# A change to a kernel

A Trainium2 kernel in raw Bass. Each change is traced through the code before it is run; then its result is given, and at the end why.

## The inputs

From the reference program:

~~~python
D_MODEL = 1024
BATCH = 1
SEQ = 256
DEPTH = 2
GRID_W = 64
NA_HEADS = 8
NA_HEAD_DIM = 64
NA_WIDTH = NA_HEADS * NA_HEAD_DIM
NA_WIN_R = 8
NA_WIN_C = 16
DA_HEADS = 4
DA_HEAD_DIM = 64
DA_V_DIM = 2 * DA_HEAD_DIM
DA_WIDTH = DA_HEADS * DA_V_DIM
MIX_WIDTH = NA_WIDTH + DA_WIDTH
IN_COLS = 4 * NA_WIDTH + 4 * DA_WIDTH
Q_BLOCK = 128
T5_BUCKETS = 32
T5_MAX_EXACT = 8
T5_MAX_DIST = 128
NORM_EPS = 1e-6
SUBLN_EPS = 1e-5
N_A_LAYERS = DEPTH // 2
N_B_LAYERS = DEPTH - N_A_LAYERS
POOL_WINDOWS = (2, 4, 8, 16)
N_POOL_GROUPS = len(POOL_WINDOWS)
POOL_GROUP = D_MODEL // N_POOL_GROUPS
HEAD_DIM = 128
N_HEADS = D_MODEL // HEAD_DIM
MOBA_BLOCK = 256
MOBA_TOPK = 3
Q_CHUNK = 64
D_FF = ((8 * D_MODEL // 3 + 255) // 256) * 256
ROPE_THETA = 10000.0
EPS = 1e-6
N_SUBLAYERS = 3
N_MOD = 3 * N_SUBLAYERS
MACARON_WEIGHT = 0.5
_drawn_inputs = setup_inputs
def setup_inputs(seed=0):
    out = dict(first_inputs(seed))
    for name, value in second_inputs(seed + 1).items():
        if name != "x":
            out[name + "_2"] = value
    return out
def setup_inputs(seed=0):
    import zlib
    import numpy as np
    out = dict(_drawn_inputs(seed))
    spreads = {}
    factors = {'norm_g': 5.13,
     'na_rpb': 4.675,
     'subln_g': 8.0,
     'final_g': 4.998,
     'kv_norm_2': 5.571,
     'k_norm_2': 8.0,
     'q_norm_2': 8.0}
    for name, (base, spread) in spreads.items():
        noise = np.random.default_rng([zlib.crc32(name.encode()), seed]).standard_normal(out[name].shape)
        drawn = base * np.exp(spread * noise) if base else spread * noise
        out[name] = __import__('jax').numpy.asarray(drawn.astype(out[name].dtype))
    for name, factor in factors.items():
        out[name] = (out[name] * factor).astype(out[name].dtype)
    return out
~~~

## The kernel

This version passes the check below. Parts that the changes do not touch are left out, as marked.

~~~python
import math
from contextlib import ExitStack
import numpy as np
import concourse.bass as bass
from concourse import mybir
ALU = mybir.AluOpType
ACT = mybir.ActivationFunctionType
AX = mybir.AxisListType
F32 = mybir.dt.float32
F32R = mybir.dt.float32r
P = 128
D = 1024
T = 256
NT = T // P
KC = D // P
DEPTH = 2
HEADS_NA, DH_NA = 8, 64
HEADS_DA, DV_DA = 4, 128
GRID_W, WIN_R, WIN_C = 64, 8, 16
DFF = 2816
GC = 256
NG = DFF // GC
NH, DH = 8, 128
UNIT = 2048
LOW_PIECE = 512
RAW, RING = 6, 4
BIASES = 2
EPS, SUB_EPS = 1e-6, 1e-5
NEG = -1e30
N_VEC = 20
QUIET = (("pool", ("up", 0, 1)), ("kv", ("up", 1, 0)))
# ... lines 32 to 38 stand in the diff
POOL_UP_FIRST = {(0, 0): (1, 2), (0, 1): (1, 2)}
POOL_KV = (0, 3)
POOL_OUT = (0, 1)
POOL_Q = (0,)
POOL_O = (0, 1, 2)
POOL_DOWN = (1, 3, 5, 7)
JOB_BANKS = (4, 5, 6)
ADA_BANK = 7
W_IN_ORDER = (2048, 2560, 3072, 0, 512, 1024, 3584, 1536)
IN_GROUPS = (("q", "b"), ("k", "b"), ("v", "b"), ("q", "a"), ("k", "a"), ("v", "a"), ("g", "b"), ("g", "a"))
class Signals:
    def __init__(self, ctx, nc, known):
        self.ctx, self.nc, self.known = ctx, nc, known
        self.sems, self.count, self.seen = {}, {}, {}
    def sem(self, kind):
        if kind not in self.sems:
            self.sems[kind] = self.ctx.enter_context(self.nc.semaphore(kind))
        return self.sems[kind]
    def inc(self, kind, *key):
        self.count[kind] = self.count.get(kind, 0) + 1
        assert (kind, key) not in self.seen, (kind, key)
        self.seen[kind, key] = self.count[kind]
        return self.sem(kind), 1
    def same(self, kind, key, other, other_key):
        self.seen[kind, key] = (other, self.seen[other, other_key])
    def at(self, kind, *key):
        assert not self.known or (kind, key) in self.known, (kind, key)
        value = self.known.get((kind, key), 1)
        if isinstance(value, tuple):
            kind, value = value
        return self.sem(kind), value
class Banks:
    def __init__(self, known):
        self.known, self.given = known, {}
    def __getitem__(self, key):
        return self.known.get(key, 0)
    def __setitem__(self, key, bank):
        self.given[key] = bank
def weight_units(w_in, w_out, ffn_in, ffn_out, pool_w, w_kv, w_q, w_o):
    units, first = [], {}
    def column_groups(name, w, groups):
        first[name] = len(units)
        for cols in groups:
            for k in range(0, KC, 4):
                for_rows = w[k * P:(k + 4) * P, :].rearrange("(k p) n -> p k n", p=P)
                units.append([for_rows[:, :, a:b] for a, b in cols])
    def row_pairs(name, w, from_row=0):
        first[name] = len(units)
        n = w.shape[0] // P
        for k in [(i + from_row) % n for i in range(0, n, 2)]:
            units.append([w[k * P:(k + 2) * P, :].rearrange("(k p) n -> p k n", p=P)])
# ... lines 90 to 97 left out
    first["pool"] = len(units)
    units.append([pool_w[0].rearrange("g (k p) n -> p (g k) n", p=P)])
# ... lines 100 to 105 left out
    return units, first
# ... lines 107 to 119 left out
def program(nc, known, x_in, w_in, w_out, ffn_in, ffn_out, pool_w, w_kv, w_q, w_o, ada_w, kv_ada_w,
            norm_cols, ada_b_cols, c_cols, na_bias, t5_bias, lam_rows, sub_cols, qk_rows,
            pool_cols, rope, causal, window_weights, identity, out):
    units, first = weight_units(w_in, w_out, ffn_in, ffn_out, pool_w, w_kv, w_q, w_o)
    NU = len(units)
    vec_src = ([(ada_w[0], i * D) for i in range(9)] + [(kv_ada_w, 0), (kv_ada_w, D)]
               + [(ada_w[1], i * D) for i in range(9)])
    HALF_SLOTS = KC // 2
# ... lines 128 to 137 left out
    share = np.cumsum(load) / load.sum()
# ... lines 139 to 155 left out
        for a, b, wait in ((*QUIET[0], 3), (*QUIET[1], 1), (("up", 0, 0), ("up", 0, 0), 3)):
# ... lines 157 to 170 left out
    with ExitStack() as ctx:
        S = Signals(ctx, nc, known.get("signals", {}))
        job_bank, acc_bank = Banks(known.get("jobs", {})), Banks(known.get("accs", {}))
        def sb(name, shape, dt=F32, where=None):
            return (where or ctx).enter_context(nc.sbuf_tensor(name, shape, dt))
        with ExitStack() as in_place:
            raw = sb("raw", [P, RAW, UNIT], where=in_place)
        w_lo = sb("w_lo", [P, RAW, UNIT], F32R)
        w_hi = sb("w_hi", [P, RING, UNIT], F32R)
# ... lines 180 to 190 left out
        ccol = sb("ccol", [P, 3, KC])
        subc = sb("subc", [P, DEPTH, KC])
        poolc = sb("poolc", [P, KC])
        lamr = sb("lamr", [P, DEPTH, 4, DH_NA])
        lamt = sb("lamt", [P, DEPTH, 8])
        stat = sb("stat", [P, 64])
        minus_half = sb("minus_half", [P, 2 * NH])
        qk_norm = sb("qk_norm", [P, 2, DH])
        trig = sb("trig", [P, NT, 2, DH // 2])
        q_scale = sb("q_scale", [P, NT, NH])
        trig_w = sb("trig_w", [P, 2, NT, 4, DH // 2])
        pool_gate = trig_w.rearrange("p w t i d -> p (w t i d)")
        qk_stage = hn[:, :, 0:512]
        ffn_tanh = hn[:, 0, 0:512].rearrange("p (t c) -> p t c", t=NT)
        ffn_gate = hn[:, 0, 512:1024].rearrange("p (t c) -> p t c", t=NT)
        ffn_act = hn[:, 1, :].rearrange("p (r t c) -> p r t c", r=2, t=NT)
        with ExitStack() as one:
            qT = {b: sb(f"q{b}T", [P, 4, T], where=one) for b in "ab"}
            kT = {b: sb(f"k{b}T", [P, 4, T], where=one) for b in "ab"}
            vv = {b: sb(f"v{b}", [P, NT, 512], where=one) for b in "ab"}
            gg = {b: sb(f"g{b}", [P, NT, 512], where=one) for b in "ab"}
            lg1 = sb("lg1", [P, 2, NT, T], where=one)
            pr1 = sb("pr1", [P, 4, NT, T], where=one)
            pT1 = sb("pT1", [P, 2, NT, T], where=one)
            bias1 = sb("bias1", [P, BIASES, NT, T], where=one)
            yn_hi = sb("yn_hi", [P, 4, T], F32R, one)
            yn_lo = sb("yn_lo", [P, 4, T], F32R, one)
        with ExitStack() as early:
            pool_rows = sb("pool_rows", [P, 2, D], where=early)
            bands = sb("bands", [P, 4, 3, P], where=early)
        kvT = sb("kvT", [P, NH, T])
        kvv = sb("kvv", [P, NT, D])
        with ExitStack() as two:
            a_hi = sb("a_hi", [P, DFF // P, T], F32R, two)
            a_lo = sb("a_lo", [P, DFF // P, T], F32R, two)
        with ExitStack() as three:
            x_hat01 = sb("x_hat01", [P, NT, D], where=three)
        with ExitStack() as four:
            q2T = sb("q2T", [P, NH, T], where=four)
            qk = sb("qk", [P, NT, D], where=four)
            rot = sb("rot", [P, NT, D], where=four)
            pr2 = sb("pr2", [P, 2, 2 * 512], where=four)
            pT2 = sb("pT2", [P, 2, 2 * 512], where=four)
            mask = sb("mask", [P, 3 * P], where=four)
            cross = sb("cross", [P, 512], where=four)
        ps = ctx.enter_context(nc.psum_tensor("ps", [P, 8, 512], F32))
        raw_in = [ctx.enter_context(nc.semaphore(f"raw_in{i}")) for i in range(RAW)]
        ada_in = [ctx.enter_context(nc.semaphore(f"ada_in{i}")) for i in range(ADA_RING)]
        bias_in = [ctx.enter_context(nc.semaphore(f"bias_in{i}")) for i in range(BIASES)]
        x_in_sem = [ctx.enter_context(nc.semaphore(f"x_loaded{t}")) for t in range(NT)]
        first_in = ctx.enter_context(nc.semaphore("first_constants_loaded"))
        const_in = ctx.enter_context(nc.semaphore("constants_loaded"))
        late_in = ctx.enter_context(nc.semaphore("late_constants_loaded"))
        mask_in = ctx.enter_context(nc.semaphore("mask_loaded"))
        out_sem = ctx.enter_context(nc.semaphore("out_stored"))
        first_consts = [(ident[:], identity), (gcols[:], norm_cols)]
        consts = [(bcols[:], ada_b_cols),
                  (ccol[:, 0, :], c_cols), (subc[:], sub_cols), (poolc[:], pool_cols),
                  (lamr[:], lam_rows), (qk_norm[:], qk_rows), (trig[:], rope)]
        N_FIRST, N_CONST = 16 * len(first_consts), 16 * len(consts)
        def bank(b, n=1):
            return ps[:, b:b + n, :].rearrange("p b c -> p (b c)")
        def st(i, n=1):
            return stat[:, i:i + n]
        NORMS = {"a0": (0, None), "a1": (1, None), "f00": (3, (0, 1)), "pool": (4, (3, 4)),
                 "f01": (5, (6, 7)), "kv": (9, (9, 10)), "f10": (6, (11, 12)), "moba": (7, (14, 15)),
                 "f11": (8, (17, 18))}
        pool_units = set()
        for layer in range(DEPTH):
            pool_units |= {first["in", layer] + k for k in POOL_IN}
            pool_units |= {first["out", layer] + k for k in POOL_OUT}
            for i in range(2):
                pool_units |= {first["up", layer, i] + k for k in (*POOL_UP, *POOL_UP_FIRST.get((layer, i), ()))}
                pool_units |= {first["down", layer, i] + k for k in POOL_DOWN}
        pool_units -= {first["up", 1, 0], first["in", 0]}
        pool_units |= {first["kv"] + k for k in POOL_KV} | {first["q"] + k for k in POOL_Q} | {first["pool"]}
        pool_units |= {first["o"] + k for k in POOL_O}
        shared_units = {first["kv"] + 1, first["up", 1, 1] + 1, first["q"] + 1, first["q"] + 3}
        assert not pool_units & shared_units
        Q_K_T = {6: 0, 8: 1, 17: 3, 20: 4}
        DA_SCORES, DA_DIFF, DA_PT, DA_OUT = (10, 13, 16, 19), (12, 15, 18, 21), (14, 17, 20, 23), (15, 18, 21, 24)
        NA_PAIRS = HEADS_NA // 2
        NA_SCORES, NA_PT, NA_OUT = (21, 23, 25, 27), (24, 26, 28, 30), (25, 27, 29, 31)
        GATE_AT = {"b": group_end(6), "a": group_end(7)}
        YT_AT = {29: 0, 31: 1}
        def short_work(layer, s):
            work = [("ada_reduce", half) for half in sum_step.get((layer, s - 1), [])]
            work += [("diff", h) for h in range(HEADS_DA) if DA_DIFF[h] == s]
            work += [("na_out", p) for p in range(NA_PAIRS) if NA_OUT[p] == s]
            work += [("da_out", h) for h in range(HEADS_DA) if DA_OUT[h] == s]
            work += [("na_pT", p) for p in range(NA_PAIRS) if NA_PT[p] == s]
            work += [("da_pT", h) for h in range(HEADS_DA) if DA_PT[h] == s]
            work += [("sub_mean", None)] if s == DA_OUT[-1] + 1 else []
            work += [("qkT", Q_K_T[s])] if s in Q_K_T else []
            work += [("yT", YT_AT[s])] if s in YT_AT else []
            work += [("na_scores", p) for p in range(NA_PAIRS) if NA_SCORES[p] == s]
            work += [("da_scores", h) for h in range(HEADS_DA) if DA_SCORES[h] == s]
            work += [("ada", half) for half in sum_step.get((layer, s), [])]
            return work
        def na_stat(h):
            return 4 + 4 * (h % 4)
        def mb_stat(t, c):
            return 4 + 8 * (2 * t + c)
        def mb_heads(c):
            return range(4 * c, 4 * c + 4)
        def mb_part(buf, t, c, k):
            n = P * (t + 1)
            return buf[:, c, k * n:(k + 1) * n]
        def da_stat(h, m):
            return 20 + 4 * (2 * (h % 2) + m)
        def half_of(name, half):
            if name in (("y", 0), ("y", 1)) and half == 1:
                return yn_hi[:], yn_lo[:]
            return h_hi[:, 4 * half:4 * half + 4, :], h_lo[:, 4 * half:4 * half + 4, :]
        def norm_cols_of(name):
            col, vecs = NORMS[name]
            if vecs is None:
                return gcols[:, col, :], None
            return mods[:, vecs[1], :], mods[:, vecs[0], :]
        PAIRS = ((0, 0), (1, 0), (1, 1))
        block = ctx.enter_context(nc.Block())
        @block.sync
        def _(sp):
            sp.dma_start(x[:, 0, :], x_in[0:P, :]).then_inc(x_in_sem[0], 16)
            for u in range(NU):
                if u >= RAW:
                    sp.wait_ge(*S.at("unit_used", u - RAW))
# ... lines 318 to 324 stand in the diff
                if u == 2:
                    sp.dma_start(x[:, 1, :], x_in[P:2 * P, :]).then_inc(x_in_sem[1], 16)
                if u == 3:
                    for to, src in consts:
                        sp.dma_start(to, src).then_inc(const_in, 16)
                for j in ada_at(u - 1):
                    if j >= ADA_RING:
                        sp.wait_ge(*S.at("ada_used", j - ADA_RING))
                    part, pair = divmod(j, HALF_SLOTS)
                    w, col = vec_src[part // 2]
                    col += 512 * (part % 2)
                    rows = w[2 * pair * P:(2 * pair + 2) * P, col:col + 512].rearrange("(k p) n -> p k n", p=P)
                    sp.dma_start(ada_raw[:, j % ADA_RING], rows).then_inc(ada_in[j % ADA_RING], 16)
            assert ada_after[-1] <= NU - 3
            for t in range(NT):
                sp.wait_ge(*S.at("x_ready", "end", t))
# ... lines 341 to 347 stand in the diff
        def _(pool):
            pool.memset(minus_half[:], -0.5).then_inc(*S.inc("minus_half_ready"))
            pool.wait_ge(*S.at("minus_half_ready"))
            def rsqrt(at, n, *key):
                pool.wait_ge(*S.at("mean_ready", *key))
                pool.tensor_tensor(st(at, n), st(at, n), minus_half[:, 0:n], ALU.pow).then_inc(
                    *S.inc("rsqrt_ready", *key))
            def low(u):
                if u in pool_units and not (("w_lo_pool", (u,)) in S.seen):
                    pool.wait_ge(*S.at("w_hi_ready", u))
                    for c in range(0, UNIT, LOW_PIECE):
                        piece = slice(c, c + LOW_PIECE)
                        ins = pool.tensor_tensor(w_lo[:, u % RAW, piece], raw[:, u % RAW, piece],
                                                 w_hi[:, u % RING, piece].bitcast(F32), ALU.subtract)
                    ins.then_inc(*S.inc("w_lo_pool", u))
                    S.same("w_lo_ready", (u,), "w_lo_pool", (u,))
            def low_first(u):
                if u in shared_units:
                    pool.wait_ge(*S.at("w_hi_ready", u))
                    for c in range(0, UNIT // 2, LOW_PIECE):
                        piece = slice(c, c + LOW_PIECE)
                        ins = pool.tensor_tensor(w_lo[:, u % RAW, piece], raw[:, u % RAW, piece],
                                                 w_hi[:, u % RING, piece].bitcast(F32), ALU.subtract)
                    ins.then_inc(*S.inc("w_lo_first", u))
            def link(ins):
                n = S.count.get("pool_chain", 0)
                ins.then_inc(*S.inc("pool_chain", n))
                pool.wait_ge(S.sem("pool_chain"), n + 1)
            def rope_keys(g):
                pool.wait_ge(*S.at("kv_copied", g))
                pool.wait_ge(*S.at("trig_ready"))
                for t in range(NT):
                    src = qk[:, t, g * 512:(g + 1) * 512].rearrange("p (h d) -> p h d", d=DH)
                    dst = rot[:, t, g * 512:(g + 1) * 512].rearrange("p (h d) -> p h d", d=DH)
                    half = DH // 2
                    cw1, sw2, cw2, sw1 = (trig_w[:, 1, t, i, :].unsqueeze(1).broadcast_to([P, 4, half])
                                          for i in range(4))
                    x1, x2, o1, o2 = src[:, :, 0:half], src[:, :, half:DH], dst[:, :, 0:half], dst[:, :, half:DH]
                    if t or g:
                        pool.wait_ge(*S.at("roped", "k", g if t else 0, 0 if t else 1))
                    c1, c2 = cross[:, 0:256], cross[:, 256:512]
                    c1, c2 = (c.rearrange("p (h d) -> p h d", h=4) for c in (c1, c2))
                    pool.tensor_tensor(o1, x1, cw1, ALU.mult)
                    pool.tensor_tensor(o2, x2, cw2, ALU.mult)
                    pool.tensor_tensor(c1, x1, sw1, ALU.mult)
                    link(pool.tensor_tensor(c2, x2, sw2, ALU.mult))
                    pool.tensor_tensor(o2, o2, c1, ALU.add)
# ... lines 395 to 465 left out
        def _(act):
            done = [0]
            def fill(upto):
                while done[0] <= min(upto, NU - 1):
                    u = done[0]
                    act.wait_ge(raw_in[u % RAW], raw_value(u))
                    if u >= RING:
                        act.wait_ge(*S.at("unit_used", u - RING))
                    act.activation(w_hi[:, u % RING, :], raw[:, u % RAW, :], ACT.Copy).then_inc(
                        *S.inc("w_hi_ready", u))
                    done[0] += 1
# ... lines 477 to 480 left out
            def norm_scale(name, t, into=hn):
                act.wait_ge(*S.at("rsqrt_ready", name, t))
                act.wait_ge(*S.at("squares_ready", name, t))
                act.activation(into[:, t, :], x[:, t, :], ACT.Copy, scale=st(t)).then_inc(
                    *S.inc("x_hat_ready", name, t))
            def high_part(name, t, half, kind="xT_done"):
# ... lines 487 to 489 left out
                act.activation(hi[:, :, t * P:(t + 1) * P], bank(b).rearrange("p (k c) -> p k c", k=4),
                               ACT.Copy).then_inc(*S.inc("h_hi_ready", name, t, half))
            def stage_second(name, t, scale, shift, part, kind="xT_done"):
                b = job_bank[kind, name, t, 1]
                if part == 0:
                    act.wait_ge(*S.at(kind, name, t, 1))
                for k in (2 * part, 2 * part + 1):
# ... lines 497 to 500 left out
                if part == 1:
# ... lines 502 to 512 left out
            def norm(name, last, front=norm_front):
                scale, shift = norm_cols_of(name)
                for part in front(name, 0):
                    part()
# ... lines 517 to 530 left out
            def copy_pT(into, b, width, *key):
                act.wait_ge(*S.at("pT_done", *key))
                act.activation(into, bank(b)[:, 0:width], ACT.Copy).then_inc(*S.inc("pT_ready", *key))
            def row_copy(name, into=row):
                for half in range(2):
                    b = job_bank["row", name, half]
                    act.wait_ge(*S.at("row_done", name, half))
                    act.activation(into[:, half * 512:half * 512 + 512], bank(b), ACT.Copy).then_inc(
                        *S.inc("row_ready", name, half))
            def exps(s, w, rs, *key):
                for t in range(NT):
                    ins = act.activation(pr1[:, w, t, :], lg1[:, s, t, :], ACT.Exp, bias=st(rs + 2 + t), scale=-1.0,
                                         accum_out=st(rs + t))
                ins.then_inc(*S.inc("exp_ready", *key))
            def load_bias(i):
                if i >= len(heads_one):
                    return
                layer, kind, h = heads_one[i]
                act.dma_start(bias1[:, i % BIASES], na_bias[layer, h] if kind == "na" else t5_bias[h]).then_inc(
                    bias_in[i % BIASES], 16)
            for into, src in first_consts:
                act.dma_start(into, src).then_inc(first_in, 16)
            act.wait_ge(*S.at("minus_half_ready"))
            act.activation(ccol[:, 1, 0:1], minus_half[:, 0:1], ACT.Exp).then_inc(*S.inc("tables_loaded"))
            def encoder_work(layer, s):
                for what, i in short_work(layer, s):
                    if what == "da_pT":
                        key = ("da", layer, i)
                        copy_pT(pT1[:, i % 2].rearrange("p k q -> p (k q)"), job_bank[("pT", *key)], 512, *key)
                    elif what == "na_pT":
                        for h in (2 * i, 2 * i + 1):
                            key = ("na", layer, h)
                            copy_pT(pT1[:, h % 2].rearrange("p k q -> p (k q)"), job_bank[("pT", *key)], 512, *key)
                    elif what == "da_out":
                        act.wait_ge(*S.at("out_done", "da", layer, i))
                        b = job_bank["out", "da", layer, i]
                        if i:
                            act.wait_ge(*S.at("sub_squares", layer, i - 1))
                        act.activation(hn[:, :, 512 + i * P:512 + (i + 1) * P],
                                       bank(b)[:, 0:NT * P].rearrange("p (t c) -> p t c", t=NT), ACT.Copy)
                        for t in range(NT):
                            ins = act.activation(row[:, t * P:(t + 1) * P], bank(b)[:, t * P:(t + 1) * P], ACT.Square,
                                                 scale=st(52 + NT * i + t), accum_out=st(44 + NT * i + t))
                        ins.then_inc(*S.inc("sub_squares", layer, i))
                    elif what == "yT":
                        for part in range(2):
                            stage_second(("y", layer), i, subc[:, layer, :], None, part, "yT_done")
                        high_part(("y", layer), i, 1, "yT_done")
                    elif what == "na_scores":
                        for h in (2 * i, 2 * i + 1):
                            act.wait_ge(*S.at("row_max_ready", "na", layer, h))
                            load_bias(heads_one.index((layer, "na", h)) + BIASES)
                            exps(h % 2, h % 4, na_stat(h), "na", layer, h)
                    elif what == "da_scores":
                        for m in range(2):
                            act.wait_ge(*S.at("row_max_ready", "da", layer, i, m))
                            if m:
                                load_bias(heads_one.index((layer, "da", i)) + BIASES)
# ... lines 589 to 595 stand in the diff
                high_part("a0", 0, 1)
                fill(2)
                act.wait_ge(*S.at("stat_filled"))
                act.activation(hn[:, 0, :], x[:, 0, :], ACT.Square, accum_out=st(0)).then_inc(
                    *S.inc("squares_ready", "a0", 0))
                fill(3)
                high_halves("a0", 1, scale, None)
                act.wait_ge(x_in_sem[1], 16)
                act.activation(hn[:, 1, :], x[:, 1, :], ACT.Square, accum_out=st(1)).then_inc(
                    *S.inc("squares_ready", "a0", 1))
                fill(4)
            for layer in range(DEPTH):
                u0 = first["in", layer]
                if layer == 0:
                    first_norm()
                else:
                    norm("a1", u0 - 1)
                if layer == 0:
                    act.wait_ge(const_in, N_CONST)
                    act.activation(ccol[:, 1, :], ccol[:, 0, :], ACT.Tanh, scale=0.5).then_inc(*S.inc("c_tanh"))
                    act.wait_ge(*S.at("lambda_dots"))
                    act.activation(lamt[:, :, 2:4], lamt[:, :, 0:2], ACT.Exp).then_inc(*S.inc("lambda_exp"))
                    load_bias(0)
                    load_bias(1)
                for s in range(32):
                    for g in range(8):
                        if s == group_end(g):
                            what, kind = IN_GROUPS[g]
                            act.wait_ge(*S.at("acc_done", "in", layer, g, 1))
                            b = acc_bank["in", layer, g]
                            if layer == 0:
                                act.wait_ge(*S.at("half_root_ready"))
                            def evacuate(into, fn=ACT.Copy, at=0, scale=1.0):
                                if layer:
                                    return act.activation(into, ps[:, b:b + 2, :], fn, scale=scale)
                                for t in range(NT):
                                    ins = act.activation(into[:, t, :], bank(b + t), fn, scale=st(at + t))
                                return ins
                            if what in "qk":
                                if g:
                                    act.wait_ge(*S.at("qkT_done", layer, {1: 0, 3: 1, 4: 3}[g], 1))
                                evacuate(qk_stage).then_inc(*S.inc("qk_staged", layer, g))
                            elif what == "v":
                                evacuate(vv[kind][:]).then_inc(*S.inc("v_ready", layer, kind))
                            else:
                                evacuate(gg[kind][:], ACT.Tanh, 2, 0.5).then_inc(*S.inc("gate_tanh", layer, kind))
                    encoder_work(layer, s)
# ... lines 643 to 652 left out
            def final_front(name, t):
                def stat():
                    final_stat(name, t)
                def scaled():
# ... lines 657 to 659 left out
                    act.activation(hn[:, t, :], hn[:, t, :], ACT.Copy, scale=st(2 + t)).then_inc(
# ... lines 661 to 673 left out
            def copy_kT(s):
                if s in K_T:
                    g = K_T[s]
                    for pair in range(2):
# ... lines 678 to 680 left out
                        act.activation(kvT[:, h0:h0 + 2, :].rearrange("p h c -> p (h c)"), bank(b), ACT.Copy).then_inc(
                            *S.inc("kT_ready", g, pair))
            def ffn(layer, i):
                name = ("up", layer, i)
                u0 = first[name]
                def high_act(g):
                    act.wait_ge(*S.at("actT_done", name, g))
                    b = job_bank["actT", name, g]
                    act.activation(a_hi[:, 2 * g:2 * g + 2, :].rearrange("p k c -> p (k c)"), bank(b),
                                   ACT.Copy).then_inc(*S.inc("a_hi_ready", name, g))
# ... lines 691 to 714 left out
            def pooled_high_half(t, half):
                b = job_bank["mix", t, half]
                act.wait_ge(*S.at("mix_done", t, half))
                act.activation(h_hi[:, 4 * half:4 * half + 4, t * P:(t + 1) * P],
                               bank(b).rearrange("p (k c) -> p k c", k=4), ACT.Copy).then_inc(
# ... lines 720 to 745 left out
            for s in range(16):
# ... lines 747 to 752 left out
                for g in [g for g in range(4) if group_end(g) == s]:
                    act.wait_ge(*S.at("acc_done", "kv", g, 1))
                    b = acc_bank["kv", g]
                    into = (qk if g < 2 else kvv)[:, :, (g % 2) * 512:(g % 2) * 512 + 512]
                    act.activation(into, ps[:, b:b + 2, :], ACT.Copy).then_inc(*S.inc("kv_copied", g))
# ... lines 758 to 778 left out
            def copy_q2T(t, c):
                b = job_bank["q2T", t, c]
                act.wait_ge(*S.at("q2T_done", t, c))
                act.activation(q2T[:, 4 * c:4 * c + 4, t * P:(t + 1) * P], bank(b).rearrange("p (h c) -> p h c", h=4),
                               ACT.Copy).then_inc(*S.inc("q2T_ready", t, c))
            def mb_exps(t, c, heads=range(4)):
                rs = mb_stat(t, c)
                for k in heads:
                    if t == 0 and k == 0 or t and k in (0, 2):
                        act.wait_ge(*S.at("row_max_ready", "mb", t, c, k // 2))
                    part = mb_part(pr2, t, c, k)
                    ins = act.activation(part, part, ACT.Exp, bias=st(rs + 4 + k), scale=-1.0, accum_out=st(rs + k))
# ... lines 791 to 839 left out
        def _(dve):
            done, low_done, sums_done = [0], [0], [0]
# ... lines 842 to 848 left out
                dve.tensor_reduce(mods[:, v, 4 * half:4 * half + 4], bank(b).rearrange("p (k c) -> p k c", k=4),
                                  AX.X, ALU.add).then_inc(*S.inc("ada_reduced", v, half))
                if half == 0:
                    return
                dve.wait_ge(*S.at("ada_reduced", v, half))
                m = mods[:, v, :]
                link(dve.tensor_tensor(m, m, bcols[:, v, :], ALU.add))
                i = v if v < 9 else v - 11
                scale_of = {1: 3, 4: 4, 7: 5} if v < 9 else {1: 6, 4: 7, 7: 8}
                if v in (9, 10):
                    i, scale_of = v - 9, {1: 9}
                if i in scale_of:
                    ins = dve.scalar_tensor_tensor(out=m, in0=m, scalar=1.0, in1=gcols[:, scale_of[i], :],
                                                   op0=ALU.add, op1=ALU.mult)
                elif i in (2, 8):
                    ins = dve.tensor_scalar(m, m, 1.0, 0.25, ALU.add, ALU.mult)
                elif v == 5:
                    ins = dve.scalar_tensor_tensor(out=m, in0=m, scalar=1.0, in1=poolc[:], op0=ALU.add, op1=ALU.mult)
                elif i == 5:
                    ins = dve.tensor_scalar(m, m, 1.0, None, ALU.add)
                else:
                    ins = dve.tensor_scalar(m, m, 1.0, None, ALU.mult)
                ins.then_inc(*S.inc("mod_ready", v))
                dve.wait_ge(*S.at("mod_ready", v))
            def ada(j):
                part, pair = divmod(j, HALF_SLOTS)
                dve.wait_ge(ada_in[j % ADA_RING], 16 * (j // ADA_RING + 1))
                acc = bank(ADA_BANK)
                for i in range(2):
                    k = 2 * pair + i
                    src, c = ada_raw[:, j % ADA_RING, i, :], ccol[:, 2, k:k + 1]
                    if k == 0:
                        link(dve.tensor_scalar(acc, src, c, None, ALU.mult))
                        continue
                    into = acc
                    if k == KC - 1:
                        into = ada_acc[:, part % 2, :]
                        if part >= 2:
                            dve.wait_ge(*S.at("ada_sumT_done", (part - 2) // 2, part % 2))
                    ins = dve.scalar_tensor_tensor(out=into, in0=src, scalar=c, in1=acc, op0=ALU.mult, op1=ALU.add)
                    if i == 0:
                        link(ins)
                ins.then_inc(*S.inc("ada_used", j))
                dve.wait_ge(*S.at("ada_used", j))
            def lows(upto):
                while low_done[0] <= min(upto, NU - 1):
                    u = low_done[0]
# ... lines 896 to 901 stand in the diff
                        S.same("w_lo_ready", (u,), "w_lo_dve", (u,))
                    low_done[0] += 1
            def low_second(u):
                if u in shared_units:
                    dve.wait_ge(*S.at("w_hi_ready", u))
                    piece = slice(UNIT // 2, UNIT)
                    dve.tensor_tensor(w_lo[:, u % RAW, piece], raw[:, u % RAW, piece],
                                      w_hi[:, u % RING, piece].bitcast(F32), ALU.subtract).then_inc(
                        *S.inc("w_lo_dve", u))
                    S.same("w_lo_ready", (u,), "w_lo_dve", (u,))
            def sums(upto):
                while sums_done[0] <= min(upto, NU - 1):
                    u = sums_done[0]
                    for v, half in HALVES:
                        e = sum_unit.get((v, half), NU)
                        if e + 4 == u and up_sum(e) is None:
                            reduce_vector(v, half)
                    for j in ada_at(u):
                        ada(j)
                    sums_done[0] += 1
            def fill(upto):
                while done[0] <= min(upto, NU - 1):
                    u = done[0]
                    lows(u)
                    sums(u)
                    done[0] += 1
            def norm_mean(name, t):
                dve.wait_ge(*S.at("squares_ready", name, t))
                dve.tensor_scalar(st(t), st(t), 1.0 / D, EPS, ALU.mult, ALU.add).then_inc(
                    *S.inc("mean_ready", name, t))
            def stage_first(name, t, scale, shift, kind="xT_done"):
                b = job_bank[kind, name, t, 0]
                dve.wait_ge(*S.at(kind, name, t, 0))
                both = bank(b).rearrange("p (k c) -> p k c", k=4)
                def wide(cols):
                    return cols[:, 0:4].unsqueeze(2).broadcast_to([P, 4, P])
                ins = dve.tensor_tensor(both, both, wide(scale), ALU.mult)
                if shift is not None:
                    link(ins)
                    ins = dve.tensor_tensor(both, both, wide(shift), ALU.add)
                ins.then_inc(*S.inc("staged_first", name, t))
                S.same("h_staged", (name, t, 0), "staged_first", (name, t))
            def low_part(name, t, half, kind="xT_done"):
                dve.wait_ge(*S.at("h_hi_ready", name, t, half))
                b = job_bank[kind, name, t, half]
                hi, lo = half_of(name, half)
                tok = slice(t * P, (t + 1) * P)
                dve.tensor_tensor(lo[:, :, tok], bank(b).rearrange("p (k c) -> p k c", k=4),
# ... lines 950 to 1077 left out
            def encoder_work(layer, s):
                for what, h in short_work(layer, s):
                    if what == "ada_reduce":
                        reduce_vector(*h)
                    elif what == "qkT":
                        q_or_k, kind = IN_GROUPS[h]
                        into = (qT if q_or_k == "q" else kT)[kind]
                        for pair in range(2):
                            dve.wait_ge(*S.at("qkT_done", layer, h, pair))
                            b = job_bank["qkT", layer, h, pair]
                            dve.tensor_scalar(into[:, 2 * pair:2 * pair + 2, :].rearrange("p k c -> p (k c)"), bank(b),
# ... lines 1089 to 1396 left out
            rope_queries(1, 0)
            query_mean(1, 0)
            q_factor(0, 1)
            mb_logits(0, 1)
            mb_out(0, 0)
            q_factor(1, 0)
            mb_logits(1, 0, (0, 1))
            low_part("o", 0, 0, "yT_done")
            mb_logits(1, 0, (2, 3))
            rope_queries(1, 1)
            query_mean(1, 1)
            fill(o + 3)
            mb_out(0, 1)
            low_part("o", 0, 1, "yT_done")
            q_factor(1, 1)
            mb_logits(1, 1)
            mb_out(1, 0)
            low_part("o", 1, 0, "yT_done")
            update11 = add_update(("o",), "f11", "o")
            update11(0)
            mb_out(1, 1)
            norm_mean("f11", 0)
            low_part("o", 1, 1, "yT_done")
            norm("f11", first["up", 1, 1] - 1, update11, begun=True)
            ffn(1, 1)
            update = add_update(("down", 1, 1), "end", ("down", 1, 1))
            for t in range(NT):
                update(t)
        @block.tensor
        def _(pe):
            uses, last_job = [], {b: None for b in JOB_BANKS}
            def job(kind, key, freed):
                b = next(iter(last_job))
                before = last_job.pop(b)
                if before:
                    pe.wait_ge(*S.at(*before))
                last_job[b] = freed
                job_bank[(kind, *key)] = b
                return b
            def acc_use(key, freed):
                n = len(uses)
                if n >= 2:
                    pe.wait_ge(*S.at(*uses[n - 2]))
                uses.append(freed)
                acc_bank[key] = 2 * (n % 2)
                return 2 * (n % 2)
            def half_step(u, t, nk, k_in_lhs, lhs, banks, start, stop, done=None):
                hi, lo = lhs
# ... lines 1445 to 1453 stand in the diff
                                      start=first_mm[c], stop=False)
                            first_mm[c] = False
                if u in shared_units:
                    pe.wait_ge(*S.at("w_lo_first", u))
                pe.wait_ge(*S.at("w_lo_ready", u))
                for k in range(nk):
                    for c, b in enumerate(banks):
                        ins = pe.matmul(bank(b), hi[:, k_in_lhs + k, tok], wl[:, k, c * 512:(c + 1) * 512],
                                        start=False, stop=stop and k == nk - 1)
                if done:
                    ins.then_inc(*S.inc("acc_done", *done))
                    if t == NT - 1:
                        S.same("unit_used", (u,), "acc_done", done)
                elif t == NT - 1:
                    ins.then_inc(*S.inc("unit_used", u))
            def ada_sum(v, half):
                pe.wait_ge(*S.at("ada_used", (2 * v + half) * HALF_SLOTS + HALF_SLOTS - 1))
                b = job("ada", (v, half), ("ada_reduced", v, half))
                for k in range(4):
                    ins = pe.transpose(bank(b)[:, k * P:(k + 1) * P], ada_acc[:, half, k * P:(k + 1) * P], ident[:])
                ins.then_inc(*S.inc("ada_sumT_done", v, half))
            def ada_jobs(u):
                for v, half in HALVES:
                    if sum_unit.get((v, half)) == u:
                        ada_sum(v, half)
            def lhs_wait(kinds):
                for kind in kinds:
                    pe.wait_ge(*S.at(*kind))
            def column_product(name, groups, ready, freed, after):
                u0, b = first[name if name in first else name[0]], {}
                for s, (g, t, i) in enumerate(column_steps(groups)):
                    if g not in b:
                        b[g] = acc_use((*name, g), freed(g))
                    if g == 0:
                        lhs_wait(ready(t, (i,)))
                    half_step(u0 + 2 * g + i, t, 4, 4 * i, (h_hi, h_lo), [b[g] + t], i == 0, i == 1,
                              done=(*(name if name[0] != "up" else (name,)), g, t) if i == 1 else None)
                    if t == 1:
                        ada_jobs(u0 + 2 * g + i)
                    after(s)
            def row_pair_half(name, n, i, t, lhs, b, k_in_lhs=None):
                u0 = first[name if name in first else name[0]]
                half_step(u0 + i, t, 2, 2 * i if k_in_lhs is None else k_in_lhs, lhs, [b[t], b[t] + 1], i == 0,
                          i == n - 1, done=(name, t) if i == n - 1 else None)
                if t == 1:
                    ada_jobs(u0 + i)
            def row_pair_product(name, n, lhs, ready, freed, after=lambda n: None, next_norm=None):
                b = {}
# ... lines 1502 to 1623 left out
            warm_up(WARM_UP[0])
            pe.wait_ge(first_in, N_FIRST)
            for layer in range(DEPTH):
                name = f"a{layer}"
                if layer == 0:
                    norm_T(name, 0)
                    warm_up(WARM_UP[1])
# ... lines 1631 to 1699 left out
            wh = w_hi[:, u % RING, :].rearrange("p (g k n) -> p g k n", g=4, k=2)
            wl = w_lo[:, u % RAW, :].rearrange("p (g k n) -> p g k n", g=4, k=2)
            def pool_product(t, b, groups):
                tok = slice(t * P, (t + 1) * P)
                lhs_wait([("w_hi_ready", u), ("w_lo_ready", u)])
# ... lines 1705 to 1888 left out
~~~

## The check

Each version is built for the chip and then run in the instruction-level simulator with its race detector on. The run must end, and the outputs must be finite and agree with the reference within bounds. A version can fail by a data race, a semaphore race, a deadlock, NaN or inf, wrong values, a read of memory that it has not written, or a refusal by the build. The simulator fills memory that was never written with NaN and refuses most reads of bytes that still belong to an earlier tile.

## Change 1, to the kernel above

~~~diff
--- before.py
+++ after.py
@@ -32,7 +32,7 @@
 ADA_RING = 4
 ACT_T = {8: 0, 10: 1, **{4 * g + 2: g - 1 for g in range(3, NG)}}
 K_MEAN, K_T = {7: 0, 12: 1}, {19: 0, 20: 1}
-WARM_UP = (4, 4)
+WARM_UP = (3, 2)
 SUM_STEPS = (5, 7, 9, 11, 12, 14, 15, 18, 22, 29)
 POOL_IN = (0, 5, 7, 9, 10, 11, 12, 13, 14, 15)
 POOL_UP = (0, *range(5, 2 * NG, 2))
@@ -318,7 +318,10 @@
                 parts = units[u]
                 into = raw[:, u % RAW, :].rearrange("p (k n) -> p k n", k=parts[0].shape[1])
                 at = 0
-                for part in parts:
+                if u == 0:
+                    for k in range(0, 4, 2):
+                        sp.dma_start(into[:, k:k + 2, :], parts[0][:, k:k + 2, :]).then_inc(raw_in[0], 16)
+                for part in parts if u else ():
                     n = part.shape[2]
                     sp.dma_start(into[:, :, at:at + n], part).then_inc(raw_in[u % RAW], 16)
                     at += n
@@ -341,7 +344,7 @@
                 sp.dma_start(out[t * P:(t + 1) * P, :], x[:, t, :]).then_inc(out_sem, 16)
             sp.wait_ge(out_sem, 16 * NT)
         def raw_value(u):
-            return 16 * sum(len(units[i]) for i in range(u % RAW, u + 1, RAW))
+            return 16 * sum(len(units[i]) if i else 2 for i in range(u % RAW, u + 1, RAW))
         heads_one = [(layer, kind, h) for layer in range(DEPTH)
                      for kind, n in (("da", HEADS_DA), ("na", HEADS_NA)) for h in range(n)]
         @block.gpsimd
@@ -589,7 +592,13 @@
                             exps(m, 2 * (i % 2) + m, da_stat(i, m), "da", layer, i, m)
             def first_norm():
                 scale, _ = norm_cols_of("a0")
-                fill(0)
+                act.wait_ge(raw_in[0], 16)
+                act.activation(w_hi[:, 0, 0:UNIT // 2], raw[:, 0, 0:UNIT // 2], ACT.Copy).then_inc(
+                    *S.inc("first_hi_ready"))
+                act.wait_ge(raw_in[0], 32)
+                act.activation(w_hi[:, 0, UNIT // 2:UNIT], raw[:, 0, UNIT // 2:UNIT], ACT.Copy).then_inc(
+                    *S.inc("w_hi_ready", 0))
+                done[0] = 1
                 act.wait_ge(first_in, N_FIRST)
                 stage_second("a0", 0, scale, None, 0)
                 stage_second("a0", 0, scale, None, 1)
@@ -896,6 +905,8 @@
                     if u in shared_units:
                         low_second(u)
                     elif u not in pool_units:
+                        if u == 0:
+                            dve.wait_ge(*S.at("first_hi_ready"))
                         dve.wait_ge(*S.at("w_hi_ready", u))
                         dve.tensor_tensor(w_lo[:, u % RAW, :], raw[:, u % RAW, :], w_hi[:, u % RING, :].bitcast(F32),
                                           ALU.subtract).then_inc(*S.inc("w_lo_dve", u))
@@ -1445,9 +1456,11 @@
                 tok = slice(t * P, (t + 1) * P)
                 wh = w_hi[:, u % RING, :].rearrange("p (k n) -> p k n", k=nk)
                 wl = w_lo[:, u % RAW, :].rearrange("p (k n) -> p k n", k=nk)
-                pe.wait_ge(*S.at("w_hi_ready", u))
+                pe.wait_ge(*S.at("w_hi_ready", u) if u else S.at("first_hi_ready"))
                 first_mm = [start] * len(banks)
                 for k in range(nk):
+                    if u == 0 and k == nk // 2:
+                        pe.wait_ge(*S.at("w_hi_ready", 0))
                     for part in (hi, lo):
                         for c, b in enumerate(banks):
                             pe.matmul(bank(b), part[:, k_in_lhs + k, tok], wh[:, k, c * 512:(c + 1) * 512],
~~~

### Trace

1. Diff, hunk by hunk.
 - `WARM_UP` goes from (4, 4) to (3, 2): arguments of PE's `warm_up`.
 - `sp`: unit 0 is loaded by two DMAs into `raw[:, 0]`, each adding 16 to `raw_in[0]`.
 - `raw_value`: unit 0 now counts as 2 parts.
 - `first_norm`: `fill(0)` becomes two half activations with waits `raw_in[0]` at 16 and 32, a new semaphore `first_hi_ready`, and `done[0] = 1`.
 - `lows` on DVE: an extra wait on `first_hi_ready` for unit 0.
 - `half_step` on PE: unit 0 starts on `first_hi_ready` and waits `w_hi_ready` of unit 0 at `k == nk // 2`.

2. `WARM_UP`. The body of `warm_up` is left out. The visible calls are `warm_up(WARM_UP[0])`, then `pe.wait_ge(first_in, N_FIRST)`, and after `norm_T(name, 0)` the call `warm_up(WARM_UP[1])`. If the number is a repeat count, only fewer fillers run. What the body writes cannot be judged from these lines, and no visible wait depends on it.

3. DMA shapes. `into` is `raw[:, 0, :]` viewed as [128, 4, 512], provided unit 0 is one part of 512 columns. That fits `UNIT` = 2048 and the 512-wide steps of `W_IN_ORDER`. For k = 0 the write is `into[:, 0:2, :]`, elements 0..1023; for k = 2 it is 1024..2047. Sources `parts[0][:, 0:2, :]` and `[:, 2:4, :]` have shape [128, 2, 512]. The two regions are disjoint and cover the slot. For u = 0 the old loop runs over `()`; for u >= 1 it is as before. Shapes agree.

4. Counts in `raw_value`. u = 0 gives 32. u = 6 gives 16 * (2 + len(units[6])), that is 48 for a single part. u = 1 never includes index 0, since its range starts at 1. The unit-6 DMA is issued only after `sp.wait_ge(*S.at("unit_used", 0))`, and unit 0 is used only after ACT has met 32. Hence unit 6 cannot contribute to the waits at 16 or 32. The totals are consistent.

5. The wait at 16. SP issues DMA A (k = 0) and DMA B (k = 2) back to back:
 `sp.dma_start(into[:, k:k + 2, :], parts[0][:, k:k + 2, :]).then_inc(raw_in[0], 16)`.
 No wait lies between them, so both are in flight on one semaphore. ACT then does `act.wait_ge(raw_in[0], 16)` and reads `raw[:, 0, 0:UNIT // 2]`, bytes written by A alone. Does 16 imply that A has landed?
 The Trainium skill's DMA page says that a DMA's 16 is made of separate increments by engines that finish independently. It warns that when two DMAs in flight share a semaphore, a threshold for the first can be met by the second's early completions. Example with 128 partitions, so k = 16 engines: 12 engines finish A and 4 of those finish B as well. The value is 16 while 4 engines' shares of A, eight partitions each, have not landed.
 Being on SP's one queue does not help. The same page says completion is not FIFO per issuing engine.
 So different increments can meet the wait at 16, and nothing else orders A before the first activation. This is a semaphore race, with a possible stale read of `raw` behind it.

6. Is there an earlier wait that would cover A? Before this point ACT only issues `first_consts`, waits `minus_half_ready`, and runs the Exp that increments `tables_loaded`. `x_loaded0` and `first_in` belong to other DMAs. None implies A's completion, so the finding stands.

7. The wait at 32. It is the sum of A and B, and nothing else adds to `raw_in[0]` before unit 6. At 32 both have landed, so the second half is safe. The older waits on this semaphore, at 16 for one part or at a full sum, were always a total over everything issued. Only the new 16 is an intermediate value.

8. ACT bookkeeping. `done[0] = 1` makes `fill(2)` begin at unit 1. `w_hi_ready` for unit 0 is incremented once, first in its count, as before. `first_hi_ready` is incremented once with the empty key. The `S.at` readers use that same key. No duplicate assertion fires in `inc`.

9. DVE `lows`. `raw` is in a closed stack and `w_lo` has the same shape, so `w_lo[:, 0]` very probably lies over `raw[:, 0]`. Is the DVE write ordered after both ACT reads? It waits `first_hi_ready` and `w_hi_ready`, so both halves are read and `w_hi` is written in full. Unit 0 goes to DVE if `first["in", 0]` is 0, since `pool_units -= {..., first["in", 0]}`. That order of units is in left-out lines, though the diff's use of index 0 matches it. This place closes.

10. PE `half_step`. For unit 0 nk = 4, so k = 0 and 1 read `wh[:, 0:2]`, elements 0..1023, which the first activation writes. At k = 2 comes `pe.wait_ge(*S.at("w_hi_ready", 0))` before elements 1024..2047 are read. For t = 1 both waits pass at once. The `start` flags in `first_mm` are unchanged. The later pass waits `w_lo_ready`. Slot 0 of `w_hi` is rewritten by unit 4 only after `unit_used` of unit 0. Nothing here can cycle either: besides the earlier `minus_half_ready`, which Pool's opening memset signals without a wait, ACT needs only SP's DMAs for these increments.

11. Weighing. Shapes, totals, the DVE overwrite and the PE split all hold. The one fault is `act.wait_ge(raw_in[0], 16)` with two unordered DMAs on that semaphore. It is present in every schedule as an ambiguous wait, ahead of any wrong value, and is met at the start of the program. The forecast is that the race detector reports a semaphore race on `raw_in0`; a data race on `raw` is the second reading of the same fault.

Verdict before the run: it fails with a semaphore race (chance of passing: 10 in 100).

### Result

The version failed with a semaphore race.

~~~text
SemaphoreRace: Activation (I-1406) waits for semaphore $100 raw_in0 >= 16, which can be met by SP (I-53) (incremented it to 16) and also by SP (I-54) (incremented it to 32): on hardware the wait may pass after either.
~~~

## Trying a fix

Step 5 found this fault: SP's I-53 and I-54, the two half loads of unit 0, both raise `raw_in0`, so Activation's I-1406 at 16 is ambiguous. The first half needs its own semaphore; both the second wait and `raw_value` must then count one load.

~~~diff
--- before.py
+++ after.py
@@ -236,4 +236,5 @@
         ps = ctx.enter_context(nc.psum_tensor("ps", [P, 8, 512], F32))
         raw_in = [ctx.enter_context(nc.semaphore(f"raw_in{i}")) for i in range(RAW)]
+        raw_half_in = ctx.enter_context(nc.semaphore("raw_half_in"))
         ada_in = [ctx.enter_context(nc.semaphore(f"ada_in{i}")) for i in range(ADA_RING)]
         bias_in = [ctx.enter_context(nc.semaphore(f"bias_in{i}")) for i in range(BIASES)]
@@ -321,5 +322,6 @@
                 if u == 0:
                     for k in range(0, 4, 2):
-                        sp.dma_start(into[:, k:k + 2, :], parts[0][:, k:k + 2, :]).then_inc(raw_in[0], 16)
+                        sp.dma_start(into[:, k:k + 2, :], parts[0][:, k:k + 2, :]).then_inc(
+                            raw_in[0] if k else raw_half_in, 16)
                 for part in parts if u else ():
                     n = part.shape[2]
@@ -345,5 +347,5 @@
             sp.wait_ge(out_sem, 16 * NT)
         def raw_value(u):
-            return 16 * sum(len(units[i]) if i else 2 for i in range(u % RAW, u + 1, RAW))
+            return 16 * sum(len(units[i]) if i else 1 for i in range(u % RAW, u + 1, RAW))
         heads_one = [(layer, kind, h) for layer in range(DEPTH)
                      for kind, n in (("da", HEADS_DA), ("na", HEADS_NA)) for h in range(n)]
@@ -593,8 +595,8 @@
             def first_norm():
                 scale, _ = norm_cols_of("a0")
-                act.wait_ge(raw_in[0], 16)
+                act.wait_ge(raw_half_in, 16)
                 act.activation(w_hi[:, 0, 0:UNIT // 2], raw[:, 0, 0:UNIT // 2], ACT.Copy).then_inc(
                     *S.inc("first_hi_ready"))
-                act.wait_ge(raw_in[0], 32)
+                act.wait_ge(raw_in[0], 16)
                 act.activation(w_hi[:, 0, UNIT // 2:UNIT], raw[:, 0, UNIT // 2:UNIT], ACT.Copy).then_inc(
                     *S.inc("w_hi_ready", 0))
~~~

Each half now has one DMA and one semaphore, so either wait at 16 can be met only by its own load. Unit 6 raises `raw_in[0]` after `unit_used` of unit 0, which follows both waits, and `raw_value` counts it from 16. The repair adds one semaphore. The remaining risk is a fault that the first one hid, perhaps in the left-out `warm_up` or in another reader of unit 0. That risk looks small, so a pass is likely. Chance of passing: 90 in 100.

The patched version passed the check.

The pass confirms that the split load, with one semaphore per half, meets the check; the patched version was not run on a chip. The patch cures the fault and adds no order beyond each half's own load. It gives up nothing of the change and costs one more semaphore. The new `WARM_UP`, the DVE wait and the PE split passed only together, so none is proven alone. No other printed place shows the same slip.

## Why change 1 failed

The deciding rule is that a wait shows a load has landed only if its count cannot be reached before that load's full 16 has arrived. A wait for the total of all the DMAs in flight on the semaphore meets this; a wait for one of two does not. Before the change, unit 0 had one load on its semaphore, and the next load of that slot came only after `unit_used` of unit 0, so no other load could raise the count while ACT waited for unit 0.

A chip would be exposed too. The Trainium skill's page "DMA: Bandwidth & Descriptors" says that engines finish independently, that completion is not FIFO per issuing engine, and that two DMAs in flight on one semaphore let a threshold pass early, with stale data observed on trn2. The first activation could then copy stale `raw` into `w_hi`.

The trace in hindsight. The forecast was right, and step 5 decided it. Its example recounts: 12 engines finished with A plus 4 with B make 16, leaving 4 engines' shares of A, eight partitions each, outstanding. Step 7's claim that 32 is safe holds, since unit 6 waits for `unit_used` of unit 0. Step 2 rested on the left-out `warm_up` body, and step 9 on the left-out unit order and a likely overlay of `raw` and `w_lo`. The failing result settles neither; the patched version keeps the diff's `WARM_UP` and DVE lines, which supports both in the simulator. The possible stale read of `raw` in step 11 is the same fault, and the repair removes it.

To carry over. When one load is split into two DMAs so that a consumer can start on the first part, check that the wait for the first part is on a semaphore that the second DMA, in flight at the same time, does not increment.
